# A change to a kernel

A Trainium2 kernel in Tile. Each change is traced through the code before it is run; then its result is given, and at the end why.

## The inputs

From the reference program:

~~~python
D_MODEL = 2048
BATCH = 1
SEQ = 256
DEPTH = 1
N_MIXERS = 3
N_HEADS = 16
HEAD_DIM = D_MODEL // N_HEADS
D_FF = 4 * D_MODEL
CONV_WIDTH = 31
MOBA_BLOCK = 256
MOBA_TOPK = 3
MOBA_Q_CHUNK = 16
FOX_Q_BLOCK = 128
NORM_EPS = 1e-6
NEG_INF = -1e30
LAYER_MIXERS = tuple(i % N_MIXERS for i in range(DEPTH))
N_CONV = LAYER_MIXERS.count(0)
N_MOBA = LAYER_MIXERS.count(1)
N_FOX = LAYER_MIXERS.count(2)
kernel_name = 'hybrid_conv_moba_fox_decoder'
_drawn_inputs = setup_inputs
def setup_inputs(seed: int = 0) -> dict:
    key = jax.random.key(seed)
    ks = iter(jax.random.split(key, 32))
    d = D_MODEL
    sd = d ** -0.5
    return {
        'x': _normal(next(ks), (BATCH, SEQ, d), 1.0),
        'c': _normal(next(ks), (BATCH, d), 1.0),
        'norm1_g': 1.0 + _normal(next(ks), (DEPTH, d), 0.02),
        'norm2_g': 1.0 + _normal(next(ks), (DEPTH, d), 0.02),
        'mod_w': _normal(next(ks), (DEPTH, d, 6 * d), 0.5 * sd),
        'mod_b': _normal(next(ks), (DEPTH, 6 * d), 0.02),
        'mlp_w1': _normal(next(ks), (DEPTH, d, D_FF), sd),
        'mlp_w2': _normal(next(ks), (DEPTH, D_FF, d), D_FF ** -0.5),
        'conv_w_in': _normal(next(ks), (N_CONV, d, 2 * d), sd),
        'conv_b_in': _normal(next(ks), (N_CONV, 2 * d), 0.02),
        'conv_dw_w': _normal(next(ks), (N_CONV, CONV_WIDTH, d), CONV_WIDTH ** -0.5),
        'conv_dw_b': _normal(next(ks), (N_CONV, d), 0.02),
        'conv_ln_g': 1.0 + _normal(next(ks), (N_CONV, d), 0.02),
        'conv_ln_b': _normal(next(ks), (N_CONV, d), 0.02),
        'conv_w_out': _normal(next(ks), (N_CONV, d, d), sd),
        'conv_b_out': _normal(next(ks), (N_CONV, d), 0.02),
        'moba_w_qkv': _normal(next(ks), (N_MOBA, d, 3 * d), sd),
        'moba_q_g': 1.0 + _normal(next(ks), (N_MOBA, HEAD_DIM), 0.02),
        'moba_k_g': 1.0 + _normal(next(ks), (N_MOBA, HEAD_DIM), 0.02),
        'moba_w_o': _normal(next(ks), (N_MOBA, d, d), sd),
        'fox_w_in': _normal(next(ks), (N_FOX, d, 4 * d + N_HEADS), sd),
        'fox_b_f': 2.0 + _normal(next(ks), (N_FOX, N_HEADS), 0.5),
        'fox_q_g': 1.0 + _normal(next(ks), (N_FOX, HEAD_DIM), 0.02),
        'fox_k_g': 1.0 + _normal(next(ks), (N_FOX, HEAD_DIM), 0.02),
        'fox_w_o': _normal(next(ks), (N_FOX, d, d), sd),
    }
def setup_inputs(seed=0):
    import zlib
    import numpy as np
    out = dict(_drawn_inputs(seed))
    spreads = {}
    factors = {'norm1_g': 4.607,
     'norm2_g': 3.335,
     'conv_b_in': 4.783,
     'conv_ln_g': 4.246,
     'conv_ln_b': 4.767,
     'conv_b_out': 2.942,
     'conv_dw_b': 7.004}
    for name, (base, spread) in spreads.items():
        noise = np.random.default_rng([zlib.crc32(name.encode()), seed]).standard_normal(out[name].shape)
        drawn = base * np.exp(spread * noise) if base else spread * noise
        out[name] = jnp.asarray(drawn.astype(out[name].dtype))
    for name, factor in factors.items():
        out[name] = (out[name] * factor).astype(out[name].dtype)
    return out
~~~

## The kernel

This version passes the check below. Parts that the changes do not touch are left out, as marked.

~~~python
from contextlib import ExitStack
from itertools import chain
import concourse.bass as bass
import concourse.tile as tile
from concourse import mybir
from concourse._compat import with_exitstack
F32 = mybir.dt.float32
F32R = mybir.dt.float32r
AF = mybir.ActivationFunctionType
ALU = mybir.AluOpType
PSUM = bass.MemoryType.PSUM
P = 128
T = 256
D = 2048
KT = D // P
FF = 4 * D
QUARTERS = FF // D
# ... lines 18 to 29 left out
SH1, SC1, G1, SH2, SC2, G2 = range(6)
# ... lines 31 to 33 left out
COLS += [w * KT + k for w in (SH2, G2) for k in range(KT)]
RAW = 5
FIRST = 4
PE_TILES = (0, 1, 2, 9, 10, 12, 14, 15)
CONV_AT = {9: (0,), 10: (1,), 11: (2,), 12: (9,), 13: (10,), 14: (12,), 15: (14,)}
ADVANCE = {7: 24, 8: 34, 9: 34, 10: 34, 11: 34, 12: 32, 13: 37, 14: 99}
SHIFT = 2
COPY_AT = {8: 0, 9: 1, 10: 2, 11: 9, 12: 10, 13: 12}
PADDING = 960
UNSHIFTED = 7
LATE_IN = [0] * 8 + [4, 4, 4, 4, 4, 3, 2, 7]
LATE_OUT = [1, 1, 2, 2, 2, 2, 1, 1]
COLS_IN = 4
URGENT = 400
HELD = 8
EARLY_U = 5
UNSCALED = 2
# ... lines 51 to 60 stand in the diff
SUMS = {"R": "C", "Q": "A", "U": "B"}
PLACES = [[(10, (0, 0)), (19, (0, 1)), (28, (0, 2))]]
PLACES += [[(7, (c - 1, 3)), (14, (c, 0)), (21, (c, 1)), (28, (c, 2))] for c in range(1, CHUNKS - 1)]
PLACES[-1] += [(28, (CHUNKS - 2, 3))]
PLACES += [[(0, (CHUNKS - 1, n)) for n in range(4)]]
@with_exitstack
def conv_block(ctx: ExitStack, tc: tile.TileContext, x, vec, dwq, c_row, mod_r, mod_c, w_first, w_in, w_out, w1, w2, out):
    nc = tc.nc
    const = ctx.enter_context(tc.tile_pool(name="const", bufs=1))
    wts = ctx.enter_context(tc.tile_pool(name="wts", bufs=1))
    acts = ctx.enter_context(tc.tile_pool(name="acts", bufs=1))
    scratch = ctx.enter_context(tc.tile_pool(name="scratch", bufs=1, space=bass.MemoryType.DRAM))
    tmp = ctx.enter_context(tc.tile_pool(name="tmp", bufs=2))
    ps = ctx.enter_context(tc.tile_pool(name="ps", bufs=2, space=PSUM))
# ... lines 75 to 83 left out
    def col(name, j=0, n=1):
# ... lines 85 to 95 left out
    nc.gpsimd.memset(ones, 1.0)
    c_silu = const.tile([P, KT], F32, name="c_silu")
    def clear_ends(ub):
        nc.gpsimd.memset(ub[:, 0:PAD], 0.0)
        nc.gpsimd.memset(ub[:, PAD + T :], 0.0)
    for ub in ubufs:
        clear_ends(ub)
    for i in range(2):
        p = ps.tile([P, 2, 2 * T], F32, name="mm", bufs=2)
        for n in range(2):
            at = 8 * i + 4 * n
            nc.tensor.matmul(p[:, n, :], ones[0:1, :], cond[0:1, at : at + 4, :], start=True, stop=True)
        nc.scalar.activation(cond[:, 8 * i : 8 * i + 8, :].rearrange("p k n -> p (k n)"), p.rearrange("p a b -> p (a b)"), AF.Silu)
    cb = cond.rearrange("p k n -> p (k n)")
# ... lines 110 to 115 stand in the diff
    warm = const.tile([P, 2], F32, name="warm")
    other = warm[:, 1:2]
    def table(func, after):
        nc.scalar.activation(warm[:, 0:1], after, func)
    table(AF.Abs_reciprocal_sqrt, cond[:, KT - 1, 0:1])
    def urgent():
        return tc.high_priority(offset=URGENT)
    HALF = KT // 2
    raw = {}
    parts = {}
    shown = {}
    order = []
    waiting = {"raw": 0, "first": 0, "vec": 0, "x": 0}
    room = {"raw": RAW + 1, "first": FIRST + 1, "vec": 1, "x": 0}
    todo = []
    def source(key):
# ... lines 132 to 134 left out
        if kind == "col":
# ... lines 136 to 142 left out
        if kind == "up":
            return w1[key[1], key[2], key[3]]
        if kind == "down":
# ... lines 146 to 151 left out
    def top_up():
        while todo and waiting[home(todo[0])] < room[home(todo[0])]:
            key = todo.pop(0)
# ... lines 155 to 160 left out
            elif tag == "x":
                raw[key] = x_pool.tile([P, KT, T], F32, name="x1")
            else:
                raw[key] = v2
                with tc.issue_after(state["load"].ins):
                    state["load"] = nc.sync.dma_start(dwq_sb, dwq)
            with tc.issue_after(state["load"].ins) if "load" in state else ExitStack():
                if key in SPLIT_LOADS or key[0] == "down" or key[0] == "up" and key[1:3] not in [(0, n) for n in range(4)]:
                    first_half = nc.sync.dma_start(raw[key][:, 0:HALF], source(key)[:, 0:HALF])
                    with tc.issue_after(first_half.ins):
                        state["load"] = nc.sync.dma_start(raw[key][:, HALF:], source(key)[:, HALF:])
                else:
                    state["load"] = nc.sync.dma_start(raw[key], source(key))
    def take(key):
        assert order[state["used"]] == key, (order[state["used"]], key)
# ... lines 176 to 178 left out
        return raw.pop(key)
    def split_w(key, engine):
        w = take(key)
        if key[:2] == ("up", 0) and key[2] < UNSCALED:
            shown[key] = w
        halves = []
        for h in range(2):
# ... lines 186 to 188 left out
            with tc.issue_after(state["silu"]) if key == ("out", 1, 1) else ExitStack():
                state["w_hi"] = nc.scalar.activation(hi, w[:, ks, :], AF.Copy).ins
            by = nc.vector if key == ("in", HELD, 0) and h == 0 else engine
            with tc.issue_after(state["e_end"]) if key[0] == "out" and engine is nc.vector else ExitStack():
                end = by.tensor_tensor(lo, w[:, ks, :], hi.bitcast(F32), op=ALU.subtract)
            if by is nc.gpsimd:
                state["pool"] = end.ins
            halves.append((hi, lo))
        parts[key] = halves
    def split_act(dst, src, on_act=True):
        if on_act:
            state["hi_end"] = nc.scalar.activation(dst[:, :, 0:T], src, AF.Copy).ins
        else:
            nc.vector.tensor_copy(dst[:, :, 0:T], src)
        state["lo_end"] = nc.vector.tensor_tensor(dst[:, :, T : 2 * T], src, dst[:, :, 0:T].bitcast(F32), op=ALU.subtract).ins
# ... lines 204 to 233 left out
    def turn(k2):
        b = two()
        nc.vector.transpose(b.rearrange("p a t -> p (a t)"), pair_of(xs, k2).rearrange("p a t -> p (a t)"))
        nc.sync.dma_start(turned[2 * k2 : 2 * k2 + 2].rearrange("k p t -> p k t"), b)
    last_on = {}
    def ordered(engine, op):
        with tc.issue_after(last_on[engine]) if engine in last_on else ExitStack():
            last_on[engine] = op().ins
    def on_dve_next(call, *args, **kw):
        ordered("dve", lambda: call(*args, **kw))
    def on_act_next(*args, **kw):
        ordered("act", lambda: nc.scalar.activation(*args, **kw))
    def flip(dst, src):
        on_dve_next(nc.vector.transpose, dst, src)
    def store_blocks(t, b):
        flat = scratch.tile([4, 32, 4, P], F32, name="flat", bufs=4)
        ordered("act", lambda: nc.scalar.dma_start(flat.rearrange("a i g m -> (a i) (g m)"), b))
        return flat
    def load_blocks(w, flat):
        ordered("act", lambda: nc.scalar.dma_start(w.rearrange("p (a m) -> p a m", a=4), flat.rearrange("a i g m -> (i g) a m")))
# ... lines 254 to 259 left out
    def u_high(dst, t, w):
        hi, _, src = views(dst, t, w)
        on_act_next(hi, src, AF.Copy)
    def u_low(dst, t, w):
        hi, lo, src = views(dst, t, w)
        on_dve_next(nc.vector.tensor_tensor, lo, src, hi.bitcast(F32), op=ALU.subtract)
    def new_u(chunk):
        if chunk == CHUNKS - 1:
            return mp.tile([P, 4, 2 * T], F32R, name="s", bufs=5)
        return mp.tile([P, 4, 2 * T], F32R, name="u2", bufs=2)
    def flat_two():
        return two().rearrange("p a t -> p (a t)")
    def combine(a, b):
        a, b = [w.rearrange("p (k n) -> p k n", k=4) for w in (a, b)]
        for part in range(2):
# ... lines 275 to 284 left out
            nc.vector.tensor_tensor(b, a, block(0, 0), op=ALU.add)
# ... lines 286 to 289 left out
            keep("Q", a)
    def quad_key(chunk, s, name):
        q, h = divmod(chunk, 2)
        return ("up", q, 4 * h + "ABPC".index(name), s)
    def left_of(name, k):
        if name in combos:
            return [combos[name][:, k, n : n + P] for n in (0, P)]
        t, kh = {"A": (0, 0), "B": (0, 1), "U": (1, 1), "P": (1, 0)}[name]
        at = HALF * kh + k
        return [hl[at // 2][:, at % 2, n : n + P] for n in (t * P, T + t * P)]
    def down_order(chunk):
        return (0, 1) if chunk == 0 else (1, 0)
    events = []
    for at, places in enumerate(PLACES):
        slots = [("slot", at + 1, name, s, a) for s, name in SLOTS for a in range(2)]
        done = 0
        for upto, (chunk, n) in places:
# ... lines 307 to 318 stand in the diff
            return []
        ev = events[j]
        if ev[0] == "down":
            _, chunk, n, c, a = ev
            return [("down", chunk // 2, 2 * n + chunk % 2, c)] if a == 0 else []
        keys = []
        if ev[4] == 0 and ev[2] in "ABC":
            keys.append(quad_key(ev[1], ev[3], ev[2]))
        return keys
    def needs_sum(j):
        if j < len(events) and events[j][0] == "slot" and events[j][2] in "RU" and events[j][4] == 0:
            return [quad_key(events[j][1], events[j][3], SUMS[events[j][2]])]
        return []
    held_raw = {}
# ... lines 333 to 336 left out
    def script():
# ... lines 338 to 344 left out
        for j, ev in enumerate(events):
            if j + AHEAD < len(events):
                yield fresh(needs(j + AHEAD) + needs_sum(j + AHEAD + 1))
            yield at_event.get(ev, [])
    e_tiles = []
    def load_e(chunk, s):
        key = quad_key(chunk, s, "P")
        for a in range(2):
            ks = slice(a * HALF, (a + 1) * HALF)
            nc.gpsimd.dma_start(e_tiles[s][:, ks], source(key)[:, ks])
        for a in range(2):
            ks = slice(a * HALF, (a + 1) * HALF)
            nc.gpsimd.dma_start(e_tiles[s][:, ks], source(quad_key(chunk, s, "A"))[:, ks], accum_op=ALU.add)
    def weights_of(ev):
        ks = slice(ev[4] * HALF, (ev[4] + 1) * HALF)
        if ev[0] == "down":
            _, chunk, n, c, a = ev
            return raw_of(("down", chunk // 2, 2 * n + chunk % 2, c))[:, ks]
        _, chunk, name, s, a = ev
        if name in "PRU":
            return e_tiles[s][:, ks]
        return raw_of(quad_key(chunk, s, {"Q": "A"}.get(name, name)))[:, ks]
    def add_weights(ev):
        _, chunk, name, s, a = ev
        ks = slice(a * HALF, (a + 1) * HALF)
        total, other_one = e_tiles[s][:, ks], raw_of(quad_key(chunk, s, SUMS[name]))[:, ks]
        if name == "Q":
            on_dve_next(nc.vector.tensor_tensor, other_one, total, other_one, op=ALU.subtract)
        else:
            on_dve_next(nc.vector.tensor_tensor, total, total, other_one, op=ALU.add)
    def prepare(j):
        if j >= len(events):
            return
        ev = events[j]
        with urgent():
            w = weights_of(ev)
            hi = wts.tile([P, HALF, P], F32R, name="hi", bufs=6)
            lo = wts.tile([P, HALF, P], F32R, name="lo", bufs=6)
            on_act_next(hi, w, AF.Copy)
            if j + 1 < len(events) and events[j + 1][0] == "slot" and events[j + 1][2] in SUMS:
# ... lines 385 to 401 stand in the diff
        spare = ps.tile([P, 2, 2 * T], F32, name="mm", bufs=2)
        accs = [ps_two().rearrange("p a t -> p (a t)") for _ in range(2)]
        banks = {"A": whole[:, 0, :], "R": whole[:, 1, :], "P": accs[0], "U": accs[0], "Q": accs[1]}
        banks["B"], banks["C"] = [ps.tile([P, 512], F32, name=name, bufs=1) for name in ("small", "row")]
        sp, sa, s2, s4, b1, b2, b3 = room_two
        tasks = {}
        flats = []
        def at_tick(j, *fns):
            tasks.setdefault(j, []).extend(fns)
        jobs_down = [(chunk, n) for chunk in range(CHUNKS) for n in range(4)]
        def sums_of(job):
            chunk, n = job
            if job == jobs_down[-1]:
                return [(0, slice(0, 512), whole[:, 0, :])] + [(1, slice(h * T, h * T + T), accs[h][:, 0:T]) for h in range(2)]
            at = jobs_down.index(job) - (4 * CHUNKS - 6)
            p = whole if at > 0 and at % 2 else spare
            return [(t, slice(0, 512), p[:, t, :]) for t in range(2)]
        def y_at(n, t, cs):
            return y[:, t, 512 * n + cs.start : 512 * n + cs.stop]
        def preload(job):
            for t, cs, p in sums_of(job):
                on_act_next(p, y_at(job[1], t, cs), AF.Copy)
        def dve(*args, **kw):
            return lambda: on_dve_next(tt, *args, **kw)
        def turn(j, ticks, dst, t, b, w):
            stored, loaded, relu, high, low = ticks
            at_tick(j + stored, lambda: flats.append(store_blocks(t, b)))
            at_tick(j + loaded, lambda: load_blocks(w, flats.pop(0)))
            at_tick(j + relu, lambda: square_relu(w))
            at_tick(j + high, lambda: u_high(dst(), t, w))
            at_tick(j + low, lambda: u_low(dst(), t, w))
        def u_of(chunk, g):
            def tile_of():
                if u2[chunk][g] is None:
                    u2[chunk][g] = new_u(chunk)
                return u2[chunk][g]
            return tile_of
        def after_slot(j, chunk, name):
            def late(usual, at_end):
                return [usual if chunk < CHUNKS - 1 else at_end]
            if name == "U" and chunk < CHUNKS - 1:
                at_tick(j + 1, lambda: load_e(chunk + 1, 1))
            if name == "P":
                at_tick(j + 1, lambda: on_act_next(sp, banks["P"], AF.Copy))
            if name == "A":
# ... lines 447 to 464 stand in the diff
                for kk, w in enumerate(parts.pop(ev)):
                    three(banks[name], left_of(name, 4 * s + 2 * a + kk), w, s == a == kk == 0, s == a == kk == 1)
            state["mm_end"] = state["three_end"]
            if s == a == 1:
                after_slot(j, chunk, name)
            if (name, s, a) == ("U", 0, 1) and chunk < CHUNKS - 1:
                at_tick(j + 1, lambda: load_e(chunk + 1, 0))
        def down(j, ev):
            _, chunk, n, c, a = ev
            job = (chunk, n)
            steps = [(4 * c + 2 * a + kk, w, r) for kk, w in enumerate(parts[ev]) for r in sums_of(job)]
            if job == jobs_down[-1]:
                if (c, a) != (down_order(chunk)[-1], 1):
                    return
                steps = [(4 * c + 2 * a + kk, w, r) for r in sums_of(job)
                         for c in down_order(chunk) for a in range(2) for kk, w in enumerate(parts["down", chunk, n, c, a])]
            with tc.issue_after(state["mm_end"].ins):
                for k, w, (t, cs, p) in steps:
                    m = u2[chunk][k // 4][:, k % 4, :]
                    three(p, [m[:, x : x + P] for x in (t * P, T + t * P)], [x[:, cs] for x in w],
                          chunk == 0 and k == 0, (k // 4, k % 4) == (down_order(chunk)[-1], 3), False)
            state["mm_end"] = state["three_end"]
            if (c, a) == (down_order(chunk)[-1], 1):
                after_down(j, job)
        def after_down(j, job):
            chunk, n = job
            at = jobs_down.index(job)
            if chunk < CHUNKS - 1:
                for t, cs, p in sums_of(job):
                    at_tick(j + 1, lambda t=t, cs=cs, p=p: on_act_next(y_at(n, t, cs), p, AF.Copy))
                ready = [at + 1] if at < 4 * CHUNKS - 6 else [at + 2]
            else:
                j += n == 0
                for t, cs, p in sums_of(job):
                    at_tick(j + 1, lambda t=t, cs=cs, p=p: finish_y(n, t, cs, p))
                ready = [at + 2]
            for nxt in ready:
                if nxt < len(jobs_down) and jobs_down[nxt][0]:
                    at_tick(j + 2, lambda nxt=nxt: preload(jobs_down[nxt]))
        def finish_y(n, t, cs, p):
# ... lines 505 to 513 stand in the diff
        for j, ev in enumerate(events):
            prepare(j + AHEAD)
            with urgent():
                for fn in tasks.pop(j, ()):
                    fn()
                for key in at_event.get(ev, []):
                    ordered("dve", lambda: mod_col(key[1]))
            if ev[0] == "slot":
# ... lines 522 to 538 stand in the diff
                    fn()
    row_ps = []
    pending = []
    def mod_chunk(nb, kg):
        w = take(("mod", nb, kg))
        group = next(g for g in GROUPS if nb in g)
        b = group.index(nb)
        begin, end = b == 0 and kg == 0, b == len(group) - 1 and kg == 3
        if begin:
            mod_finish()
            row_ps.append(ps.tile([P, 512], F32, name="row", bufs=1))
        for k in range(4):
            state["row_end"] = nc.tensor.matmul(
                row_ps[0][32 * k : 32 * k + 32, :], cz[:, 4 * kg + k, 3 - b : 35 - b], w[:, 4 * k : 4 * k + 4, :],
                start=begin, stop=end,
            )
        if end:
            r = tmp.tile([P, 512], F32, name="rowsb", bufs=1)
            with urgent(), tc.issue_after(state["hi_end"]):
                nc.scalar.activation(r, row_ps.pop(), AF.Copy)
            pending.append(([4 * nb for nb in group], 4, r))
    def shift_row(at, w):
        if at == 0:
            row_ps.append(ps.tile([P, 512], F32, name="row", bufs=1))
# ... lines 563 to 568 left out
    def fold_shift():
# ... lines 570 to 572 left out
        with urgent():
            nc.scalar.activation(r[:, 0 : n * P], row_ps.pop()[:, 0 : n * P], AF.Copy)
            for j in range(n):
                nc.tensor.matmul(p[:, j : j + 1], r[:, j * P : (j + 1) * P], col("pick", 0, 1), start=True, stop=True)
            nc.scalar.activation(shc, p[:, 0:n], AF.Copy)
    def mod_bias(at, n, src):
        cs = slice(at, at + n)
        which, k = divmod(at, KT)
        if which in amps:
            g = col("n1g" if which == SC1 else "n2g", k, n)
            nc.vector.tensor_tensor(src, src, col("modb", at, n), op=ALU.add)
            nc.vector.tensor_tensor(amps[which][:, k : k + n], src, g, op=ALU.mult)
        else:
            return nc.vector.tensor_tensor(modc[:, cs], src, col("modb", at, n), op=ALU.add)
    def mod_finish():
        while pending:
            ats, nj, r = pending.pop(0)
            n = len(ats)
            p = ps.tile([P, 512], F32, name="row", bufs=1)
            with urgent():
                for j in range(nj):
                    state["fold_end"] = nc.tensor.matmul(
                        p[:, n * j : n * j + n], r[:, j * P : (j + 1) * P], col("pick", 0, n), start=True, stop=True
                    )
                for b, at in enumerate(ats):
                    with tc.issue_after(state["lo_end"]) if "lo_end" in state else ExitStack():
                        mod_bias(at, nj, p[:, 0 : nj * n].rearrange("p (j n) -> p n j", n=n)[:, b, :])
    def mod_col_halves(at):
        w = take(("col", at))
        which, k = divmod(at, KT)
        accs = [modc[:, at : at + 1], other]
# ... lines 604 to 608 left out
        in_order(lambda: nc.vector.scalar_tensor_tensor(
            accs[0], accs[0], other, col("modb", at), op0=ALU.add, op1=ALU.add
        ))
        if which in amps:
            in_order(lambda: nc.vector.tensor_tensor(amps[which][:, k : k + 1], accs[0], col("n1g", k), op=ALU.mult))
    def mod_col(at):
        w = take(("col", at)).rearrange("p k n -> p (k n)")
        which, k = divmod(at, KT)
        acc = modc[:, at : at + 1]
        if which == SH2 and "cond" in state:
            n = HALF * P
            for half, total in zip(state["cond"], (acc, rest2[:, k : k + 1])):
# ... lines 621 to 623 left out
        with tc.issue_after(state["e_end"]) if "e_end" in state else ExitStack():
            nc.vector.scalar_tensor_tensor(w, w, 1.0, cb, op0=ALU.mult, op1=ALU.mult, accum_out=acc)
        if which in amps:
            return nc.vector.scalar_tensor_tensor(
                amps[which][:, k : k + 1], acc, col("modb", at), col("n1g", k), op0=ALU.add, op1=ALU.mult
# ... lines 629 to 637 left out
    def mcol(which, k):
        return modc[:, which * KT + k : which * KT + k + 1]
    def column_sum(p, tiles, first=True, last=True):
        for i, s in enumerate(tiles):
            nc.tensor.matmul(
                p, ones, s, start=first and i == 0, stop=last and i == len(tiles) - 1
            )
    def inverse_root(ms, src, scale, r, then=None):
# ... lines 646 to 652 left out
        nc.vector.scalar_tensor_tensor(ms, src, EPS / scale, q, op0=ALU.add, op1=ALU.mult)
        nc.vector.scalar_tensor_tensor(r, ms, 3.0 / scale, guess, op0=ALU.subtract, op1=ALU.mult)
        return r
    def rms_factor(total, ms, r, times=1):
        return inverse_root(ms, total, 1.0 / (times * D), r)
# ... lines 658 to 665 left out
    def spread(r):
        return r[:, None, :].to_broadcast([P, 2, T])
# ... lines 668 to 670 left out
        return hl[k2]
    def scaled(k2, r):
        n = two()
        nc.vector.tensor_tensor(n, pair_of(xs, k2), spread(r), op=ALU.mult)
        return n
    def modulate(k2, n, sh, sc, h):
        for c in range(2):
            k = 2 * k2 + c
            nc.scalar.activation(h[:, c, :], n[:, c, :], AF.Identity, scale=amps[sc][:, k : k + 1], bias=mcol(sh, k))
        split_act(new_hl(k2), h)
    def squares(src, s=None):
        s = cp.tile([P, 4, T], F32, name="sq", bufs=1) if s is None else s
        nc.scalar.activation(s, src, AF.Square)
# ... lines 684 to 690 stand in the diff
        return job[0] == "up" and job[2] > 1
    quota = {("in", i): n for i, n in enumerate(LATE_IN)}
    quota.update({("out", i): LATE_OUT[i] for i in range(HALF)})
    after = {}
    for job in jobs:
        n = quota.get(job, 0)
# ... lines 697 to 706 stand in the diff
        return [("first", k) for k in ks]
    for k in range(KT):
        order += by_col(k) + held_w(k)
    order += [jobs[HELD] + (0,), ("vec", 0), jobs[HELD] + (1,)]
    parts_early = [("out", 1, 0)]
    for n, job in enumerate(jobs):
        if n >= HELD and n < len(jobs) - 1:
            order += [jobs[n + 1] + (c,) for c in range(2) if jobs[n + 1] + (c,) not in order]
        if n == len(jobs) - 1:
            plan = script()
            order += chain(*[next(plan) for _ in range(AHEAD)])
        if n == KT - 1:
            order += parts_early
        if job == ("out", 0):
            order += [("x", 0)]
        order += after[job]
    order += chain(*plan)
    def splits(job):
        for c in range(2):
            if job + (c,) in parts_early:
                continue
            on_pool = job[0] == "in" or job in POOLED
            with urgent():
                split_w(job + (c,), nc.gpsimd if on_pool else nc.vector)
    def evac(p, cs=slice(0, 2), out=None):
        t1 = two()[:, cs, :]
        t2 = two()[:, cs, :] if out is None else out
        nc.scalar.activation(t1, p[:, cs, T : 2 * T], AF.Copy)
        nc.vector.tensor_tensor(t2, p[:, cs, 0:T], t1, op=ALU.add)
# ... lines 736 to 759 left out
    for _ in range(2):
        p = ps.tile([P, 2, 2 * T], F32, name="mm", bufs=2)
        held += [pair(p[:, n, :]) for n in range(2)]
    held += [ps.tile([P, 2, T], F32, name="acc", bufs=2) for _ in range(2)]
    held += [pair(ps.tile([P, 512], F32, name=name, bufs=1)) for name in ("small", "row")]
    def in_order(op):
        with tc.issue_after(state["dve"].ins) if "dve" in state else ExitStack():
            state["dve"] = op()
    def first_mm(k, h):
        w = take(("first", k))
        with tc.issue_after(state["step_end"].ins) if k else ExitStack():
# ... lines 771 to 777 left out
    def take_col(at):
        if ("col", at) in SPLIT_LOADS:
# ... lines 780 to 786 left out
    for k in range(KT):
# ... lines 788 to 802 left out
        state["hi_end"] = nc.scalar.activation(hl[k // 2][:, c, 0:T], h, AF.Copy).ins
# ... lines 804 to 821 left out
    def tap_of(ct, j):
        return u[ct][:, j : j + T], col("dww", ct * TAPS + j)
    def tap(out, acc, ct, j):
        s, w = tap_of(ct, j)
        if j == 0:
            nc.vector.tensor_scalar(out, s, w, col("dwb", ct), op0=ALU.mult, op1=ALU.add)
        elif acc is None and ct < UNSHIFTED:
            nc.vector.tensor_scalar(out, s, w, None, op0=ALU.mult)
        elif acc is None:
            nc.vector.scalar_tensor_tensor(out, s, w, state["small"][:, T : 2 * T], op0=ALU.mult, op1=ALU.add)
        else:
            nc.vector.scalar_tensor_tensor(out, s, w, acc, op0=ALU.mult, op1=ALU.add)
    def join(out, acc, s):
        nc.vector.tensor_tensor(out, acc, s, op=ALU.add)
# ... lines 836 to 844 left out
    def stream():
        tail = iter(())
        for ct in on_dve:
            steps = conv_steps(ct)
            for _ in range((TAPS - 1) // 2):
# ... lines 850 to 853 left out
            for _ in tail:
                yield
            tail = steps
        for _ in tail:
            yield
    conv_taps = stream()
    def advance(n):
        for _ in range(n):
# ... lines 862 to 869 left out
    def add_shift(tiles, n):
        by = state["small"][:, None, T : 2 * T].to_broadcast([P, n, T])
        nc.vector.tensor_tensor(tiles, tiles, by, op=ALU.add)
    def sum_round(pairs, first=False, last=()):
        for n, tiles in enumerate(zip(*pairs)):
            for m, t in enumerate(tiles):
                g = 2 * n + m
                state["stats_end"] = nc.tensor.matmul(
                    state["small"][32 * g : 32 * g + 32, 0:T], ones[:, 0:32], t, start=first, stop=m in last,
# ... lines 879 to 883 left out
    def fold_stats(sums):
        st = ps.tile([P, 2, 2 * T], F32, name="mm", bufs=2)
        for n in range(2):
            nc.tensor.matmul(st[:, n, 0:T], col("fold", n * P, P), sums, start=True, stop=False)
        return st
    def add_stats(st, pairs, last):
        for n, (d, q) in enumerate(pairs):
            stop = last and n == len(pairs) - 1
# ... lines 892 to 894 left out
    def copy_wide(ct, both=True):
        wides[ct] = cp.tile([P, 4, T + 28], F32, name="wide", bufs=2)
        for q in range(4):
            for g in range(4):
                dst = wides[ct][32 * q : 32 * q + 32, g, :]
                src = u[ct][32 * g : 32 * g + 32, q : q + T + 28]
                if both and (g % 2 or (q, g) == (3, 2)):
                    state["copied"] = nc.vector.tensor_copy(dst, src).ins
# ... lines 903 to 905 left out
    def make_diag(ct):
        diags[ct] = cp.tile([P, 32, 32], F32, name="diag", bufs=2)
        at = PE_TILES.index(ct)
        with tc.issue_after(state["pool"]):
            nc.gpsimd.tensor_tensor(
                diags[ct],
                col("same", 0, 32)[:, None, :].to_broadcast([P, 32, 32]),
                dwq_sb[:, 32 * at : 32 * at + 32][:, :, None].to_broadcast([P, 32, 32]),
                op=ALU.mult,
            )
    def pe_conv(ct, sq=None):
        wide = wides.pop(ct)
        diag = diags.pop(ct)
        p = ps.tile([P, 2, 2 * T], F32, name="mm", bufs=2)[:, 0, 0:T] if sq is None else ps_two()[:, 0, :]
        if sq is not None:
            nc.tensor.matmul(p, col("ident", 0, P), state["shift"], start=True, stop=False)
# ... lines 922 to 927 left out
        with urgent():
            if ct == 14:
                nc.vector.scalar_tensor_tensor(cv(ct), p, col("dwb", ct), state["shift"], op0=ALU.add, op1=ALU.add)
            elif sq is None:
                nc.scalar.activation(cv(ct), p, AF.Identity, bias=col("dwb", ct))
            else:
                nc.vector.tensor_scalar(cv(ct), p, col("dwb", ct), None, op0=ALU.add)
                nc.scalar.activation(sq, p, AF.Square, bias=col("dwb", ct))
    def gate(i, t2):
        sg = two()[:, 0, :]
        state["sg"] = nc.scalar.activation(sg, t2[:, 1, :], AF.Sigmoid, bias=col("b_in", KT + i))
        u[i] = ubufs[i % len(ubufs)]
        nc.vector.scalar_tensor_tensor(
            u[i][:, PAD : PAD + T], t2[:, 0, :], col("b_in", i), sg, op0=ALU.add, op1=ALU.mult
# ... lines 942 to 947 left out
    with urgent():
        split_w(jobs[HELD] + (0,), nc.gpsimd)
        take(("vec", 0))
        with tc.issue_after(state["w_hi"]):
            gate(0, held[0])
        for i in range(1, 6):
            gate(i, held[i])
        with tc.issue_after(state["sg"].ins):
            split_w(jobs[HELD] + (1,), nc.gpsimd)
        with tc.issue_after(state["w_hi"]):
            gate(6, held[6])
        gate(7, held[7])
    advance(ADVANCE[HELD - 1])
    for n, job in enumerate(jobs):
        if n < HELD:
            continue
        for ct in CONV_AT.get(n, ()) + ((15,) if n == KT - 1 else ()):
            make_diag(ct)
# ... lines 966 to 973 stand in the diff
            with tc.issue_after(state["sg"].ins) if n == HELD else ExitStack():
                copy_wide(COPY_AT[n], False)
        if n == KT - 1:
            for key in parts_early:
                split_w(key, nc.gpsimd)
        kind, i = job[0], job[-1]
        if kind == "out" and i > 0:
            p = ps_two()
        elif not by_tokens(job):
            p = ps.tile([P, 2, 2 * T], F32, name="mm", bufs=2)
        if by_tokens(job) and i == 2:
            sums = ps.tile([P, 2, 2 * T], F32, name="mm", bufs=2)
        plain = kind == "up" and job[1] == 0 and i < UNSCALED
        if job == ("up", 0, 0):
            mm(p, 0, job + (0,), xa, range(SIDE))
            for at in range(2 * UNSCALED):
                shift_row(at, shown.pop(("up", 0, at // 2, at % 2)))
# ... lines 991 to 993 left out
        elif job in K_OUTER:
# ... lines 995 to 997 left out
        elif kind == "in":
            rows = list(after[job]) if i < KT - 1 else []
# ... lines 1000 to 1002 left out
            for c in range(2) if i < KT - 1 else (1, 0):
                for ks in (range(HALF), range(HALF, KT)):
                    mm(p, c, job + (c,), hl, ks, i == KT - 1)
                    with tc.issue_after(state["mm_end"].ins):
# ... lines 1007 to 1015 left out
        if kind == "in":
# ... lines 1017 to 1027 left out
            for ct in CONV_AT.get(n, ()):
                with tc.issue_after(state["mm_end"].ins):
                    mix(ct)
            advance(ADVANCE.get(n, 0))
            if n == KT - 2:
                with tc.issue_after(state["mm_end"].ins):
# ... lines 1034 to 1038 left out
            with tc.issue_after(state["conv_end"].ins):
                stats(2)
            with tc.issue_after(state["stats_end"].ins):
# ... lines 1042 to 1045 left out
            table(AF.Abs_reciprocal_sqrt, sq[:, 2, 0:1])
            sums = two()[:, 0, :]
            rows = after[job][COLS_IN:]
            with urgent(), tc.issue_after(state["conv_end"].ins):
                sum_round([(cv(k), sq[:, k - 12, :]) for k in (12, 13)], last=(1,))
                sum_round([(cv(14), sq[:, 2, :])], last=(0,))
                nc.scalar.activation(sums, state["small"][:, 0:T], AF.Copy)
            with tc.issue_after(state["stats_end"].ins):
                mods(rows[:1])
            with urgent(), tc.issue_after(state["row_end"].ins):
                st = fold_stats(sums)
                add_stats(st, [(cv(15), sq15[:, 1, :])], True)
            conv_pool.__exit__(None, None, None)
            early_scope.__exit__(None, None, None)
# ... lines 1060 to 1065 stand in the diff
            top_up()
            with tc.issue_after(state["sum_end"].ins):
                mods(rows[1:-1])
            nc.vector.tensor_tensor(gb, modc[:, G1 * KT : G1 * KT + KT], col("b_out", 0, KT), op=ALU.mult)
            with urgent():
                mu = cvp.tile([P, T], F32, name="mu")
                mu2 = cvp.tile([P, T], F32, name="mu2")
                factor = ps.tile([P, 512], F32, name="small", bufs=1)
                ms = factor[:, T : 2 * T]
                nc.scalar.activation(mu, st[:, 0, 0:T], AF.Copy, scale=1.0 / D)
                nc.scalar.activation(mu2, st[:, 0, 0:T], AF.Square, scale=1.0 / D)
                nc.vector.scalar_tensor_tensor(ms, st[:, 1, 0:T], 1.0 / D, mu2, op0=ALU.mult, op1=ALU.subtract)
                r = inverse_root(ms, ms, 1.0, factor[:, 0:T], AF.Silu)
            for k2 in range(HALF):
                e = two()
                f = ps_two()
                with urgent():
                    nc.gpsimd.tensor_tensor(e, pair_of(cvs, k2), spread(mu), op=ALU.subtract)
                    state["e_end"] = nc.vector.tensor_tensor(e, e, spread(r), op=ALU.mult).ins
                    for c in range(2):
                        k = 2 * k2 + c
                        with tc.issue_after(state["hi_end"]) if k2 else ExitStack():
                            state["silu"] = nc.scalar.activation(
                                f[:, c, :], e[:, c, :], AF.Silu, bias=col("lnb", k), scale=col("lng", k)
                            ).ins
                    split_act(new_hl(k2), f, k2 % 2 == 0)
            state["e_end"] = state["lo_end"]
            with tc.issue_after(state["row_end"].ins):
# ... lines 1094 to 1098 left out
            mp = ctx.enter_context(tc.tile_pool(name="mlp", bufs=1, side="right"))
            shz = mp.tile([P, KT, 32], F32, name="u2", bufs=2)
            nc.gpsimd.memset(shz, 0.0)
            u2 = [[None] * 2 for _ in range(CHUNKS)]
            combos = {}
            turned = scratch.tile([KT, P, T], F32, name="turned")
            xa = [None] * HALF
            continue
        if kind == "out":
# ... lines 1108 to 1111 left out
            with urgent():
# ... lines 1113 to 1115 left out
                nc.vector.tensor_tensor(xp, t2, xp, op=ALU.add)
            ss = two()
            nc.scalar.activation(ss, xp, AF.Square)
            if i == 0:
                nc.gpsimd.tensor_tensor(sqacc, ss[:, 0, :], ss[:, 1, :], op=ALU.add)
            elif i < HALF - 1:
                for c in range(2):
                    nc.gpsimd.tensor_tensor(sqacc, sqacc, ss[:, c, :], op=ALU.add)
# ... lines 1124 to 1129 left out
            if i % 2 == 0:
                four = mp.tile([P, 4, 2 * T], F32R, name="s", bufs=5)
            xa[i] = four[:, 2 * (i % 2) : 2 * (i % 2) + 2, :]
            split_act(xa[i], a)
            turn(i)
            if i == IN_PSUM[0]:
                state["cond"] = []
                for h in range(2):
                    half = ps.tile([P, 2, 2 * T], F32, name="mm", bufs=2).rearrange("p a b -> p (a b)")
                    nc.scalar.activation(half, cb[:, h * HALF * P : (h + 1) * HALF * P], AF.Copy)
                    state["cond"].append(half)
            if i == IN_PSUM[-1] + 1:
                del state["cond"]
            mods(after[job])
            if i == HALF - 2:
                table(AF.Abs_reciprocal_sqrt, ss[:, 0, 0:1])
            if i == HALF - 1:
                mod_finish()
                cs = slice(SH2 * KT, SH2 * KT + KT)
                nc.vector.tensor_tensor(rest2, rest2, col("modb", SH2 * KT, KT), op=ALU.add)
                nc.vector.tensor_tensor(modc[:, cs], modc[:, cs], rest2, op=ALU.add)
                nc.scalar.activation(shz[:, :, 0], modc[:, SH2 * KT : SH2 * KT + KT], AF.Copy)
# ... lines 1152 to 1155 left out
        elif kind == "up":
# ... lines 1157 to 1164 left out
                    for c in range(2):
                        at = 2 * i + c
                        nc.scalar.activation(t2[:, c, :], t2[:, c, :], AF.Relu, bias=shc[:, at : at + 1])
                    nc.vector.tensor_tensor(a, t2, t2, op=ALU.mult)
                if i == 0:
                    u2[0][0] = new_u(0)
                split_act(u2[0][0][:, 2 * i : 2 * i + 2, :], a)
            elif i == 3:
                u2[0][1] = new_u(0)
                with urgent():
                    for t in range(2):
                        flip(room_two[4 + t], sums[:, t, :])
            mods(after[job])
            if i == 1:
# ... lines 1179 to 1184 stand in the diff
    mlp()
def kernel(x, c, norm1_g, norm2_g, mod_w, mod_b, mlp_w1, mlp_w2, conv_w_in, conv_b_in, conv_dw_w,
           conv_dw_b, conv_ln_g, conv_ln_b, conv_w_out, conv_b_out, **unused):
    import numpy as np
    import concourse.bacc as bacc
    from concourse.bass_utils import run_bass_kernel_spmd
    def cols(a):
        return np.asarray(a).reshape(-1, P).T
    def blocks(w):
        kk, n = w.shape
        return np.ascontiguousarray(w.reshape(kk // D, KT, P, n // P, P).transpose(3, 0, 2, 1, 4))
    dww = np.asarray(conv_dw_w)[0].reshape(TAPS, KT, P).transpose(2, 1, 0).reshape(P, KT * TAPS)
    taps = np.zeros((32, D), np.float32)
    taps[:TAPS] = np.asarray(conv_dw_w)[0]
# ... lines 1199 to 1205 left out
    mod_c = m.T.reshape(6 * KT, P, D)[COLS]
# ... lines 1207 to 1235 left out
    out = nc.dram_tensor("out", (P, 2, D), F32, kind="ExternalOutput").ap()
# ... lines 1237 to 1240 left out
    return np.ascontiguousarray(y.transpose(1, 0, 2).reshape(T, D))[None]
~~~

## The check

Each version is built for the chip and then run in the instruction-level simulator with its race detector on. The run must end, and the outputs must be finite and agree with the reference within bounds. A version can fail by a data race, a semaphore race, a deadlock, NaN or inf, wrong values, a read of memory that it has not written, or a refusal by the build. The simulator fills memory that was never written with NaN and refuses most reads of bytes that still belong to an earlier tile. Tile gives a tile its slot at its first write; tiles of one tag take their slots in the order in which the code first writes them, while other ready work may be reordered; a deadlock over slots is found when the kernel is built.

## Change 1, to the kernel above

~~~diff
--- before.py
+++ after.py
@@ -51,10 +51,9 @@
 K_OUTER = [("out", 0), ("up", 0, 1)]
 SIDE = 14
 SPLIT_LOADS = [("col", SC1 * KT + KT - 1), ("col", SH1 * KT + KT - 1), ("first", KT - 1)]
-POOLED = [("out", i) for i in range(6)] + [("up", 0, 1), ("up", 0, 2)]
+POOLED = [("out", i) for i in range(6)]
 IN_PSUM = range(1, 6)
-LATE_GATE = {("up", 0): [1, 1, 2, 2]}
-GATES_EARLY = 6
+GATES = [3, 3, 3, 3, 2, 2]
 CHUNKS = 8
 AHEAD = 5
 SLOTS = [(0, name) for name in "PRCAQB"] + [(1, "P"), (0, "U")] + [(1, name) for name in "RCAQBU"]
@@ -110,6 +109,7 @@
     nc.scalar.activation(c_silu, col("c", 0, KT), AF.Silu)
     state = {"used": 0}
     modc = const.tile([P, 6 * KT], F32, name="modc")
+    nc.gpsimd.memset(modc, 0.0)
     for w in (SC1, G1, SC2, G2):
         nc.vector.tensor_scalar(col("modb", w * KT, KT), col("modb", w * KT, KT), 1.0, None, op0=ALU.add)
     amps = {w: const.tile([P, KT], F32, name=f"amp{w}") for w in (SC1, SC2)}
@@ -307,12 +307,10 @@
             events += slots[done:upto] + [("down", chunk, n, c, a) for c in down_order(chunk) for a in range(2)]
             done = upto
     at_event = {}
-    gates_left = [("col", G2 * KT + k) for k in range(GATES_EARLY, KT)]
-    for chunk in range(CHUNKS - 2):
-        at_event["down", chunk, 1, down_order(chunk)[0], 0] = [gates_left.pop(0)]
-    for n in (2, 3):
-        for a in range(2):
-            at_event["down", CHUNKS - 2, n, 1, a] = [gates_left.pop(0)]
+    gates_left = [("col", G2 * KT + k) for k in range(KT)]
+    for places, count in zip(PLACES, GATES):
+        for _, (chunk, n) in places[:count]:
+            at_event["down", chunk, n, down_order(chunk)[0], 0] = [gates_left.pop(0)]
     assert not gates_left
     def needs(j):
         if j >= len(events):
@@ -385,17 +383,17 @@
                 add_weights(events[j + 1])
             on_dve_next(nc.vector.tensor_tensor, lo, w, hi.bitcast(F32), op=ALU.subtract)
             parts[ev] = [[x[:, 4 * kk : 4 * kk + 4, :].rearrange("p k n -> p (k n)") for x in (hi, lo)] for kk in range(2)]
-    def fetch(n):
-        pieces = []
-        for t in range(2):
-            b = room_two[2 * (n % 3) + t]
-            for g in range(4):
-                nc.sync.dma_start(
-                    b[32 * g : 32 * g + 32, :].rearrange("p (a t) -> p a t", t=32),
-                    turned[4 * n : 4 * n + 4, :, 32 * (4 * t + g) : 32 * (4 * t + g) + 32].rearrange("k (a p) t -> p (k a) t", p=32),
-                )
-            pieces.append(b)
-        return pieces
+    residual = {}
+    def fetch():
+        tile_of = mp.tile([P, 4, 512], F32, name="s", bufs=5)
+        for n in range(len(residual) // 2, len(residual) // 2 + 2):
+            for t in range(2):
+                b = residual[n, t] = tile_of[:, 2 * (n % 2) + t, :]
+                for g in range(4):
+                    state["load"] = nc.sync.dma_start(
+                        b[32 * g : 32 * g + 32, :].rearrange("p (a t) -> p a t", t=32),
+                        turned[4 * n : 4 * n + 4, :, 32 * (4 * t + g) : 32 * (4 * t + g) + 32].rearrange("k (a p) t -> p (k a) t", p=32),
+                    )
     def mlp():
         tt = nc.vector.tensor_tensor
         whole = ps.tile([P, 2, 2 * T], F32, name="mm", bufs=2)
@@ -447,18 +445,18 @@
                 at_tick(j + 1, lambda: on_act_next(sa, banks["A"], AF.Copy))
                 at_tick(j + 2, dve(s2, sa, banks["R"], op=ALU.subtract), dve(s4, sp, s2, op=ALU.add))
                 at_tick(j + 3, dve(s4, banks["C"], s4, op=ALU.subtract), lambda: flip(b1, s4))
-                turn(j, (7, 10, *late(18, 12), *late(20, 12), *late(21, 13)), u_of(chunk, 1), 0, b1, b1)
+                turn(j, (*late(7, 4), *late(10, 8), *late(18, 13), *late(20, 13), *late(21, 14)), u_of(chunk, 1), 0, b1, b1)
             if name == "Q":
                 at_tick(j + 1, dve(s2, banks["Q"], s2, op=ALU.add))
                 at_tick(j + 2, lambda: on_dve_next(nc.vector.scalar_tensor_tensor, sp, s2, -1.0, sp, op0=ALU.mult, op1=ALU.subtract),
                         lambda: flip(b2, sp))
-                turn(j, (6, 9, *late(16, 11), *late(19, 11), *late(20, 12)), u_of(chunk, 1), 1, b2, b2)
+                turn(j, (*late(6, 3), *late(9, 7), *late(16, 12), *late(19, 12), *late(20, 13)), u_of(chunk, 1), 1, b2, b2)
             if name == "B":
                 at_tick(j + 1, dve(sa, banks["B"], sa, op=ALU.add), lambda: flip(b3, sa))
-                turn(j, (5, 8, *late(15, 10), *late(18, 10), *late(19, 11)), u_of(chunk, 0), 0, b3, b3)
+                turn(j, (*late(5, 3), *late(8, 6), *late(15, 11), *late(18, 11), *late(19, 12)), u_of(chunk, 0), 0, b3, b3)
             if name == "U":
                 at_tick(j + 1, dve(s2, banks["U"], s2, op=ALU.add), lambda: flip(s4, s2))
-                turn(j, (4, 7, *late(14, 9), *late(17, 9), *late(18, 10)), u_of(chunk, 0), 1, s4, s4)
+                turn(j, (*late(4, 2), *late(7, 5), *late(14, 9), *late(17, 9), *late(18, 10)), u_of(chunk, 0), 1, s4, s4)
         def slot(j, ev):
             _, chunk, name, s, a = ev
             with tc.issue_after(state["mm_end"].ins):
@@ -505,9 +503,8 @@
             s = y_at(n, t, cs)
             at_d = slice(512 * n + cs.start, 512 * n + cs.stop)
             on_dve_next(tt, s, p, cb[:, at_d], op=ALU.mult)
-            on_dve_next(tt, s, s, residual[n][t][:, cs], op=ALU.add)
+            on_dve_next(tt, s, s, residual[n, t][:, cs], op=ALU.add)
             nc.sync.dma_start(out[:, t, at_d], s)
-        residual = {}
         at_tick(events.index(("down", CHUNKS - 2, 2, 1, 0)) + 1, lambda: preload((CHUNKS - 2, 3)))
         for t, w in enumerate((s4, sp)):
             turn(0, (0, 4, 8, 8, 9), u_of(0, 1), t, (b1, b2)[t], w)
@@ -522,17 +519,17 @@
                 slot(j, ev)
             else:
                 down(j, ev)
-            if ev == ("down", CHUNKS - 2, 3, 0, 0):
+            if ev == ("down", CHUNKS - 3, 3, 0, 0):
+                ordered("dve", lambda: nc.vector.transpose(flipped, modc[:, 4 * KT : 6 * KT]))
                 gates = scratch.tile([1, D], F32, name="gates")
+                for g in range(4):
+                    nc.gpsimd.dma_start(
+                        gates[0].rearrange("(k g j) -> g k j", k=KT, g=4)[g], flipped[32 * g + KT : 32 * g + 2 * KT, :]
+                    )
+                nc.gpsimd.dma_start(cb, gates.to_broadcast([P, D]))
+            if ev in (("slot", CHUNKS - 1, "Q", 1, 1), ("down", CHUNKS - 2, 2, 1, 1)):
                 with tc.issue_after(state["load"].ins):
-                    stored = nc.sync.dma_start(gates[0].rearrange("(k p) -> p k", p=P), modc[:, G2 * KT : G2 * KT + KT])
-                with tc.issue_after(stored.ins):
-                    state["load"] = nc.sync.dma_start(cb, gates.to_broadcast([P, D]))
-            if ev[0] == "down" and ev[3:] == (down_order(ev[1])[0], 0):
-                job = ev[1:3]
-                if job[0] == CHUNKS - 1:
-                    with tc.issue_after(state["load"].ins):
-                        residual[job[1]] = fetch(job[1])
+                    fetch()
         with urgent():
             for j in sorted(tasks):
                 for fn in tasks[j]:
@@ -684,7 +681,6 @@
         return s
     late = [("mod", nb, kg) for nb in ROWS for kg in range(4)] + [("col", SH2 * KT + k) for k in range(COLS_IN, KT)]
     cols_in = [("col", SH2 * KT + k) for k in range(COLS_IN)]
-    last = [("col", G2 * KT + k) for k in range(GATES_EARLY)]
     jobs = [("in", i) for i in range(KT)] + [("out", i) for i in range(HALF)]
     jobs += [("up", 0, i) for i in range(4)]
     def by_tokens(job):
@@ -697,10 +693,7 @@
         after[job], late = late[:n], late[n:]
         if job == ("in", KT - 1):
             after[job] = cols_in + after[job]
-        if job[:2] in LATE_GATE:
-            n = LATE_GATE[job[:2]][job[2]]
-            after[job], last = last[:n], last[n:]
-    assert not late and not last
+    assert not late
     def by_col(k):
         return [("col", SC1 * KT + k), ("col", SH1 * KT + k)]
     def held_w(*ks):
@@ -966,8 +959,6 @@
         if n < len(jobs) - 1:
             splits(jobs[n + 1])
         else:
-            for s in range(2):
-                load_e(1, s)
             for j in range(AHEAD):
                 prepare(j)
         if n in COPY_AT:
@@ -1060,6 +1051,7 @@
             x_pool = ctx.enter_context(tc.tile_pool(name="res", bufs=1))
             room["x"] = 1
             shc = x_pool.tile([P, 2 * UNSCALED], F32, name="shc")
+            flipped = x_pool.tile([P, 32], F32, name="flipped")
             gb = x_pool.tile([P, KT], F32, name="gb")
             rest2 = x_pool.tile([P, KT], F32, name="rest2")
             nc.gpsimd.memset(rest2, 0.0)
@@ -1179,6 +1171,8 @@
                 room_two = [flat_two() for _ in range(6)] + [tmp.tile([P, 512], F32, name="rowsb", bufs=1)]
                 combos = {name: mp.tile([P, HALF, 2 * P], F32R, name="s", bufs=5) for name in "RCQ"}
                 e_tiles += [mp.tile([P, KT, P], F32, name="s", bufs=5) for _ in range(2)]
+                for s in range(2):
+                    load_e(1, s)
                 y = xs.rearrange("p k t -> p (k t)").rearrange("p (b f) -> p b f", b=2)
             if i == 2:
                 combine(*room_two[1:3])
~~~

### Trace

1. Hunks in order.
 - Constants: POOLED loses two up jobs, and GATES replaces LATE_GATE and GATES_EARLY.
 - `modc` gets a Pool memset to 0.
 - `at_event` is rebuilt from PLACES and GATES.
 - `fetch` writes two `mp` tiles of tag "s" instead of `room_two`.
 - Chunk 7's `turn` ticks change for stores and loads (and a little for relu, high and low).
 - `finish_y` indexes `residual[n, t]`.
 - The gate row goes through a DVE transpose into `flipped`, then Pool DMAs through `gates` into `cb`, one chunk earlier.
 - The `last` columns leave the up jobs.
 - `load_e(1, s)` moves from the last up job to the end of up job 1.
 - `flipped` is a new [128,32] tile in `x_pool`.

2. Gate schedule. PLACES[0] is (0,0),(0,1),(0,2). PLACES[c] for c = 1..6 starts (c-1,3),(c,0),(c,1). Counts 3,3,3,3,2,2 sum to 16, matching `range(KT)`. Trips: (0,0),(0,1),(0,2); (0,3),(1,0),(1,1); (1,3),(2,0),(2,1); (2,3),(3,0),(3,1); (3,3),(4,0); (4,3),(5,0). All are distinct, each key uses `down_order(chunk)[0]`, and each exists in `events`; `assert not gates_left` holds. `script()` yields `at_event.get(ev, [])` per event from the same dictionary that the main loop reads, after that event's prepared keys, so the `take` order agrees with `order`.

3. Could an extra column load starve the raw ring? A column sits behind the weights for j+5. At a stop before index 7 (A, second half), the A weights are still held for Q, but only the two down weights follow them before the column. Before index 14 (U), `add_weights` for U's second half runs in the prepare of index 14, at j+4, so B is already consumed. RAW+1 = 6 keys may wait, and the older ones, apart from those still held such as A, have readers emitted before the column's. No cycle appears.

4. Are all gates done before `flipped`? The trigger `("down", 5, 3, 0, 0)` is the third event of that job (order c=1, then c=0) and lies in PLACES[6]. The last gate is at (5,0) in PLACES[5]. `ordered("dve", ...)` keeps the transpose behind them, and Tile makes its dependency on `modc` explicit.

5. Does the transpose read unwritten columns? The range 4*KT:6*KT is SC2 then G2. `mod_bias` for SC2 writes `amps`, never `modc`, so those 16 columns would be NaN. The line `nc.gpsimd.memset(modc, 0.0)` fills them; later writers of other columns are WAW-tracked.

6. Layout. The DVE transposes 32×32 blocks in place, as the Trainium skill states for VectorE's transpose path. So `flipped[32g+c, j]` = `modc[32g+j, 64+c]`. Rows 32g+16..32g+31 are G2's k = 0..15. Destination `"(k g j) -> g k j"` with k=16, g=4 gives j=32; element 128k+32g+j is feature k*128+p with p=32g+j. Both sides are [16,32]. Four DMAs cover all 2048 elements, and `cb` then reads the tile; Tile orders that read after the four writes. Values are right.

7. Is `cb` still needed when overwritten? Its readers are `mod_col` (all 16 gates before the trigger) and `finish_y`, used only for chunk 7. The earlier overwrite is safe, with the WAR tracked. A Pool DMA without cast is legal on that queue.

8. `residual`. The first `fetch` has length 0, so n=0,1; the second has length 4, so n=2,3. `tile_of[:, 2*(n % 2) + t, :]` gives four distinct [128,512] slices; the rearranges match on [32,16,32]. The tile is 8192 bytes per partition, the size of the others in tag "s" (4·512·4, 16·128·4, 8·256·4).

9. Slots of tag "s", bufs=5. First writes are now: four xa tiles, e0, e1, the combos (from job 2's combine on), F1, F2, then chunk 7's two u tiles. e0 takes the free slot, and e1 and the three combos need all four xa slots. Could that block? The visible xa matmul is in up 0; lines 995-997 and the token matmuls are left out. `load_e` comes after job 1's matmuls, and no printed xa reader depends on e or on a combo. Previously the same five tiles also displaced all xa, only with e last. No cycle can be shown.

10. The tail of that ring. Put chunk 7's A,1,1 at position 0: Q ends at 2, B 4, U 6, downs (6,2) at 7–10, (6,3) at 11–14, (7,0) from 15. F1 is emitted at 2, F2 at 8, u(7,1) at 13, u(7,0) at 15. By position 2, e0 (U, s=0), R and C have had their last readers; Q's last is at 2 itself, e1's by 6. Four new tiles against five released ones. F1 sits on the sync queue ahead of later weight loads, but its slot waits only on readers whose weights were taken, hence loaded, earlier. No circle arises.

11. Chunk 7 ticks. A: store 4, load 8, high 13, low 14. Q: 5, 9, 14, 15. B: 7, 10, 15, 16. U: 8, 11, 15, 16. FIFO `flats`: stores A,Q,B,U and loads A,Q,B,U agree; at tick 8 A's pop was appended before U's store. Flip of b1 is at 3, before its store at 4; b2 at 4 before 5; b3 at 5 before 7; s4 at 7 before 8. Down (7,0) with c=1 starts at 15, and tick 15's tasks run before that event, so u(7,1) is complete. c=0 starts at 17, after tick 16. Order closes.

12. `finish_y` for (7,0) is emitted after position 18, later than F1 at 2; F2 likewise precedes n=2,3. The `residual` names are assigned before these uses.

13. Moving the up splits to DVE: `tensor_tensor` with SBUF operands is legal; the `issue_after` on `e_end` in `split_w` applies only to "out". `state["pool"]` keeps an earlier value, and `make_diag` runs only in the "in" jobs. Removing the columns from the up jobs leaves `after[job]` empty, and `mods([])` has nothing to take.

14. `load_e(1)` writes P, then accumulates A into the same bytes. The skill warns that an accumulating DMA must wait for earlier accesses; Tile's WAW tracking on the tile supplies that wait, as in later chunks. Space: `flipped` adds 128 bytes; no total can be formed.

15. Forecast: the riskiest access is the earlier `load_e(1, s)` taking xa slots before the combos, closed as far as printed by its place after job 1's matmuls. The NaN risk in the transpose is closed by the memset. A pass is expected, with residual doubt on slots.

Verdict before the run: it passes the check (chance of passing: 84 in 100).

### Result

The version passed the check. It also gave the right result on a Trainium2 chip.

## Why change 1 passed

A near version read memory that it had not written, or went out of bounds:

~~~text
RuntimeError: Attempt to read data for sbuf tensor modc_116 (id: 19) accessed memory that's partially uninitialized
~~~

From that version to this one:

~~~diff
--- before.py
+++ after.py
@@ -110,4 +110,5 @@
     state = {"used": 0}
     modc = const.tile([P, 6 * KT], F32, name="modc")
+    nc.gpsimd.memset(modc, 0.0)
     for w in (SC1, G1, SC2, G2):
         nc.vector.tensor_scalar(col("modb", w * KT, KT), col("modb", w * KT, KT), 1.0, None, op0=ALU.add)
~~~

The easiest place to break was the new `nc.vector.transpose(flipped, modc[:, 4 * KT : 6 * KT])`. The old store read only `modc[:, G2 * KT : G2 * KT + KT]`, columns 80 to 95, each written by `mod_col` in the new version. The transpose reads columns 64 to 95, so it also takes the 16 SC2 columns. On the printed path for SC2, `mod_bias`, the result goes to `amps[which]` and not to `modc`; which SC2 columns come that way lies partly in left-out lines.

`nc.gpsimd.memset(modc, 0.0)` gives all 96 columns a value before any other writer, and Tile orders the later writers after it.

The near version differs by that line alone. Its message says that a read of `modc_116` met memory that is "partially uninitialized". It names no reader, but the kernel before the change passed without the memset, and the transpose is the only new read of `modc` that reaches beyond the G2 columns. All 16 G2 columns are written by then, so the unwritten ones are among SC2's. The rule, a read of never-written memory can fail the check, comes from the check's text and the message.

The zeros never reach the output: they land in rows 32g to 32g+15 of `flipped`, while the DMAs take `flipped[32 * g + KT : 32 * g + 2 * KT, :]`. Likely the near version would give right values on a chip; not run.

The trace in hindsight. Step 5 decided it: it names the columns and the line. The near run confirms the line; its message names `modc` but not the columns. Step 7 is false in "Its readers are `mod_col` ... and `finish_y`": printed lines also read those bytes in `nc.scalar.activation(half, cb[...], AF.Copy)` and in `table(AF.Abs_reciprocal_sqrt, cond[:, KT - 1, 0:1])`. Both come before the gates, so the overwrite is still safe. The recounts in steps 2, 4, 8, 10 and 11 hold: 16 gates, 8192 bytes per tile, and the tick positions of chunk 7. Step 9 rested on left-out lines for the readers of `xa`, and step 3 on the left-out `home`. The pass settles those slot doubts for this build, and the chip run gave the right result.

To carry over. When a change replaces a narrow read with a wider block read, such as a 32-column transpose where 16 columns are wanted, check that every column in the block has a writer, even those whose results are thrown away.
